# A change to a kernel

A Trainium2 kernel in raw Bass. Each change is traced through the code before it is run; then its result is given, and at the end why.

## The inputs

From the reference program:

~~~python
D_MODEL = 1024
BATCH = 1
SEQ = 1024
DEPTH = 1
CHUNK = 64
Q_BLOCK = 128
EPS = 1e-6
MIX_WIDTH = D_MODEL
SB_HEAD_DIM = 64
SB_HEADS = (MIX_WIDTH // 2) // SB_HEAD_DIM
SB_WIDTH = SB_HEADS * SB_HEAD_DIM
MLA_V = 64
MLA_HEADS = (MIX_WIDTH - SB_WIDTH) // MLA_V
MLA_WIDTH = MLA_HEADS * MLA_V
MLA_NOPE = 64
MLA_ROPE = 32
MLA_Q_RANK = 384
MLA_KV_RANK = 256
ROPE_THETA = 10000.0
IN_SPLITS = (SB_WIDTH, SB_WIDTH, SB_WIDTH, MLA_Q_RANK, MLA_KV_RANK, MLA_ROPE)
IN_WIDTH = sum(IN_SPLITS)
MEM_TOKENS = 256
MEM_HEADS = 4
MEM_HEAD_DIM = D_MODEL // MEM_HEADS
N_GROUPS = 4
EXPERTS_PER_GROUP = 4
N_EXPERTS = N_GROUPS * EXPERTS_PER_GROUP
EXPERT_TOP_K = 2
EXPERT_FF = 512
kernel_name = "hybrid_stickbreak_mla_mem_hmoe_layer"
~~~

The reference program's inputs, by name, type and shape:

~~~text
x: float32 [1, 1024, 1024]
mem: float32 [1, 256, 1024]
positions: int32 [1, 1024]
norm_mix_g: float32 [1024]
w_in: float32 [1024, 2208]
mla_q_norm_g: float32 [384]
w_uq: float32 [384, 768]
mla_kv_norm_g: float32 [256]
w_ukv: float32 [256, 1024]
mla_qn_g: float32 [64]
mla_qr_g: float32 [32]
mla_kn_g: float32 [64]
mla_kr_g: float32 [32]
sb_out_g: float32 [512]
mla_out_g: float32 [512]
w_o: float32 [1024, 1024]
norm_mem_g: float32 [1024]
mem_src_g: float32 [1024]
w_mq: float32 [1024, 1024]
w_mkv: float32 [1024, 2048]
mem_qhead_g: float32 [256]
mem_khead_g: float32 [256]
w_mo: float32 [1024, 1024]
norm_moe_g: float32 [1024]
w_group: float32 [1024, 4]
b_group: float32 [4]
w_router: float32 [1024, 16]
b_router: float32 [16]
w_gate: float32 [16, 1024, 512]
w_up: float32 [16, 1024, 512]
w_down: float32 [16, 512, 1024]
~~~

## The kernel

This version passes the check below. Parts that the changes do not touch are left out, as marked.

~~~python
import math
import numpy as np
import concourse.bass as bass
from concourse import mybir
from contextlib import ExitStack
F32 = mybir.dt.float32
F32R = mybir.dt.float32r
BF16 = mybir.dt.bfloat16
I32 = mybir.dt.int32
ACT = mybir.ActivationFunctionType
ALU = mybir.AluOpType
AX = mybir.AxisListType
P = 128
SEQ, DM, MEM = 1024, 1024, 256
T, DC, MT = SEQ // P, DM // P, MEM // P
EPS = 1e-6
HEADS, HD = 8, 64
PAIRS = HEADS // 2
NOPE, ROPE = 64, 32
QK = NOPE + ROPE
HALF = ROPE // 2
QR, KVR = 384, 256
SBW = HEADS * HD
MLA0 = 3 * SBW
MLAW = QR + KVR + ROPE
THETA = 10000.0
MH, MHD = 4, 256
NG, EG = 4, 4
# ... lines 29 to 34 stand in the diff
SLOTS = (2 * SEQ) // P + NE
TAB = SLOTS + 2
PARTS = 4
BIG = 64.0
# ... lines 39 to 48 left out
def blocks(kind, u):
    return GRP * (UNITS[kind][u][1] + 1)
GROUPS = (("w_v", 2 * SBW, SBW), ("w_q", 0, SBW), ("w_k", SBW, SBW), ("w_cq", MLA0, QR), ("w_ckv", MLA0 + QR, KVR + ROPE),
          ("w_mk0", 0, 512), ("w_mk1", 512, 512), ("w_mv0", 1024, 512), ("w_mv1", 1536, 512))
IN_GROUPS = 5
# ... lines 54 to 58 left out
ORDER = [*range(T)]
FIRST = {"sb": 1, "mla": 0}
def row(kind, n):
    u, k = divmod(n, ROWS)
    return u, (k // 2 + FIRST[kind]) % GRP, k % 2
ROW_STEPS = {("sb", 8): {-1: (0, 1), 0: (2,), 2: (3,), 3: (4,), 4: (5,), 5: (6,), 6: (7,)},
             ("sb", 4): {-1: (0, 1), 0: (2, 3), 1: (4, 5), 2: (6, 7)},
             ("mla", 8): {j: (j,) for j in range(8)},
             ("mla", 4): {j: (2 * j, 2 * j + 1) for j in range(4)}}
SCORE_STEPS = {("sb", 8): {0: (2, 3), 3: (4, 5), 5: (6, 7)},
               ("sb", 4): {0: (2, 3), 1: (4, 5), 2: (6, 7)},
               ("mla", 8): {j: (j + 1,) for j in range(1, 7)},
# ... lines 71 to 76 stand in the diff
        for half in range(n):
            rounds.append(((kind, key, half), engine))
    for t in range(T):
        add("x", t, "dve")
# ... lines 81 to 87 left out
        add("ckv", i, "act", 1)
    for m in range(MT):
        add("mk", m, "act")
    for u in range(N_UNITS):
# ... lines 92 to 104 stand in the diff
    for j in range(T - 1):
        add("mqT", j, "act")
        add("hT", j + 1, "dve")
        if j >= 1:
# ... lines 109 to 119 left out
def moe_layer(nc, x, mem, positions, norm_mix_g, w_in, mla_q_norm_g, w_uq, mla_kv_norm_g, w_ukv,
# ... lines 121 to 123 left out
    ROUNDS = transposition_rounds()
    ROUND = {key: i for i, (key, _) in enumerate(ROUNDS)}
    LAST = {(kind, u): ROUND[kind, u, blocks(kind, u) - 1, 1] for kind in ("sb", "mla") for u in range(N_UNITS)}
    EMPTIED = []
    seen = {"act": 0, "dve": 0}
    for _, engine in ROUNDS:
        seen[engine] += 1
        EMPTIED.append((engine, seen[engine]))
# ... lines 132 to 136 left out
    with ctx:
# ... lines 138 to 142 left out
        arena = small("arena", [P, ARENA])
        base = nc.sbuf_base - 4 * ARENA
        def over(name, dt, at, *dims):
            assert at + math.prod(dims) <= ARENA
            return nc.alloc_sbuf_tensor_at(name, [P, *dims], dt, offset=base + 4 * at)
        psum = ctx.enter_context(nc.psum_tensor("psum", [P, 8, 512], F32))
        def cut(at, *dims):
            n = math.prod(dims)
            assert at + n <= ARENA
            v = arena[:, at:at + n]
            if len(dims) == 2:
                v = v.rearrange("p (a b) -> p a b", a=dims[0])
            elif len(dims) == 3:
                v = v.rearrange("p (a b c) -> p a b c", a=dims[0], b=dims[1])
            return v
# ... lines 158 to 165 left out
        for g, (name, _, n) in enumerate(GROUPS):
            at = 24576 if g % 2 else 16384
            w_raw.append(cut(at, DC, n))
            w_split.append((over(name + "_high", F32R, at + DC * n, DC, n), over(name + "_rest", F32R, at, DC, n)))
# ... lines 170 to 177 left out
        qT = cut(32768, PAIRS, SEQ)
        kT = cut(36864, PAIRS, SEQ)
        v_sb = cut(40960, T, SBW)
        cT = cut(45056, 5, SEQ)
        f_sb = cut(0, 3, SEQ)
        g_sb = cut(3072, 3, SEQ)
        def row_buffers(kind, first, second):
            bufs = {}
            for b, at in ((0, first), (1, second)):
                for r in range(GRP):
                    n = P * (GRP + r + 1)
                    if b == 0 or not last_row(kind, r):
                        for a in range(2):
                            bufs[r, a, b] = cut(at, n)
                            at += n
            def at_row(u, r, a):
                return bufs[r, a, 0 if last_row(kind, r) else u % 2]
# ... lines 195 to 198 left out
        mqT_h = cut(16384, HEADS, SEQ)
        mkT_h = cut(24576, HEADS, SEQ)
        v_mla = cut(32768, T, SBW)
        w_q = cut(12288, 3, HEADS * QK)
        w_kv = ((cut(14592, 512), cut(15104, 512)), (cut(15616, 512), junk[:, 0:512]))
        sq_q = cut(36864, 2, HEADS, QK)
        sq_k = cut(38400, 2, HEADS, NOPE)
# ... lines 206 to 211 stand in the diff
        wmq_raw = over("w_mq_raw", F32, 24576, DC, DM)
        wmq_split = (over("w_mq_high", F32R, 32768, DC, DM), over("w_mq_rest", F32R, 24576, DC, DM))
        mvo_raw = over("mvo_raw", F32, 0, DC, DM)
        mvo_split = (over("mvo_high", F32R, 16384, DC, DM), over("mvo_rest", F32R, 0, DC, DM))
# ... lines 216 to 252 left out
        before = small("before", [P, P])
        ones = small("ones", [P, P])
        cos = small("cos", [P, T, HALF])
        sin = small("sin", [P, T, HALF])
# ... lines 257 to 262 left out
        invf = small("invf", [P, HALF])
# ... lines 264 to 273 left out
        crst = small("crst", [P, 3 * T])
# ... lines 275 to 342 left out
        s_t = sem("transposition_bank_full")
        s_te = {"act": sem("transposition_bank_emptied_by_act"), "dve": sem("transposition_bank_emptied_by_dve")}
# ... lines 345 to 360 left out
        s_o = sem("sb_output_copied")
        s_wuq = sem("w_uq_loaded")
        s_cr = sem("mla_down_rstd")
        s_red = sem("mla_squares_summed")
        s_p3 = sem("mla_up_product")
        s_q3 = sem("mla_up_copied")
        s_qkf = sem("mla_heads_ready")
        s_ms = sem("mla_scores_full")
        s_nb = sem("mla_maximum_ready")
        s_e = sem("mla_exp_ready")
        s_pn = sem("mla_probabilities_ready")
        s_mpv = sem("mla_value_product")
        s_mo = sem("mla_output_copied")
# ... lines 374 to 443 left out
        s_dve = sem("dve_own")
# ... lines 445 to 449 left out
        def bank(i):
            return psum[:, i, :]
# ... lines 452 to 454 left out
            return bank((6, 7, 0, 1)[n % 4])
        def copied(m):
            engine = COPIED_BY[PRODUCTS[m][0]]
# ... lines 458 to 463 stand in the diff
                return slice(t * P, (t + 1) * P)
            def load_tile(n):
                if n >= XIN:
                    sp.wait_ge(s_t, ROUND[("x", n - XIN, 1)] + 1)
# ... lines 468 to 489 left out
            with nc.allow_non_contiguous_dma(reason="small gain vectors laid along the partitions"):
                for dst, src in ((gmh[:, 0:2], mem_qhead_g.rearrange("(c p) -> p c", p=P)),
# ... lines 492 to 494 left out
                                 (gk96[0:NOPE, 0:1], mla_kn_g.rearrange("(p c) -> p c", c=1)),
                                 (gq96[:, NOPE:QK], mla_qr_g.partition_broadcast(P)),
                                 (gk96[0:NOPE, 1:2], mla_qn_g.rearrange("(p c) -> p c", c=1)),
                                 (gk96[:, NOPE:QK], mla_kr_g.partition_broadcast(P)),
# ... lines 499 to 519 left out
            sp.wait_ge(s_te["act"], EMPTIED[ROUND[("mk", 1, 1)]][1])
# ... lines 521 to 525 left out
                sp.dma_start(mvo_dram[:, DM * c:DM * (c + 1)], mvo0[:, c, :]).then_inc(s_vspill, 16)
            sp.wait_ge(s_vspill, 16 * DC)
            sp.wait_ge(s_pr, len(PRODUCTS))
            sp.dma_start(w_q, chunks(w_uq, 0, HEADS * QK)).then_inc(s_wuq, 16)
            for k in range(2):
                for half in range(2):
                    sp.dma_start(w_kv[k][half], w_ukv[rows(k), 512 * half:512 * half + 512]).then_inc(s_wuq, 16)
            sp.wait_ge(s_o, N_UNITS)
            sp.dma_start(wo_raw[:, :, :], chunks(w_o, 0, DM)).then_inc(s_wo, 16)
            for h in range(HEADS):
                sp.wait_ge(s_ms, ROWS * (PAIRS + h // 2 + 1))
                sp.dma_start(wmq_raw[:, h, :], w_mq[rows(h), :]).then_inc(s_wmq[h], 16)
            def load_x(j):
                sp.dma_start(x_in[:, j % 2, :], x2[rows(ORDER[j]), :]).then_inc(s_x[j % 2], 16)
            sp.wait_ge(s_mo, N_UNITS)
# ... lines 541 to 587 left out
        def _(pool):
# ... lines 589 to 624 left out
            pool.wait_ge(s_qkf, T)
# ... lines 626 to 666 left out
        def _(act):
# ... lines 668 to 671 left out
            def empty(key, dst, src):
                i = ROUND[key]
                act.wait_ge(s_t, i + 1)
# ... lines 675 to 688 left out
            def input_high(key, dst):
                for half in range(2):
                    i = ROUND[(*key, half)]
                    act.wait_ge(s_t, i + 1)
# ... lines 693 to 719 left out
            def down_turned(kind, i):
                j = ROUND[(kind, i, 0)]
                act.wait_ge(s_t, j + 1)
                first, n = (0, 3) if kind == "cq" else (3, 2)
                for c in range(n):
                    do(act.activation(cT[:, first + c, i * P:(i + 1) * P], bank(j % 2)[:, c * P:(c + 1) * P], ACT.Copy,
                                      scale=gcq[:, first + c:first + c + 1]), s_te["act"] if c == n - 1 else None)
# ... lines 727 to 805 left out
            for dst, src in ((sin, rtmp[:, 0, :]), (cos, rtmp[:, 1, :])):
                do(act.activation(dst[:, :, :].rearrange("p a b -> p (a b)"), src, ACT.Sin), s_rot)
            weight_high(8)
            def mem_key_turned(m):
                for half in range(2):
                    j = ROUND[("mk", m, half)]
                    act.wait_ge(s_t, j + 1)
                    src = bank(j % 2).rearrange("p (h c m) -> p h c m", h=2, c=2)
                    for c in range(2):
                        do(act.activation(mkT0[:, 4 * half + c:4 * half + 4:2, m * P:(m + 1) * P], src[:, :, c, :], ACT.Copy,
                                          scale=gmh[:, c:c + 1]), s_te["act"] if c else None)
# ... lines 817 to 820 left out
            def take(n):
                u, r, a = row("sb", n)
                L = P * (GRP * UNITS["sb"][u][1] + r + 1)
                src = pair(1 + a)[:, 0:L]
                act.wait_ge(s_s, n + 1)
                if n >= 3:
                    act.wait_ge(s_w, n - 2)
                do(act.activation(f_sb[:, n % 3, 0:L], src, ACT.Sigmoid, scale=-(HD ** -0.5)), s_f)
# ... lines 829 to 835 stand in the diff
                empty((kind, u, j, a), bufs[:, k % 4, lo:512], bank(i % 2)[:, lo:512])
            def mvo_taken(n):
                act.wait_ge(s_pr, FIRST_OF[MO] + n + 1)
                do(act.activation(mvo0[:, n // 2, 512 * (n % 2):512 * (n % 2) + 512], mvo_bank(n), ACT.Copy), s_pc["act"])
            def attention(kind, bufs, s_done, one):
                for n in range(ROWS):
                    one(n)
# ... lines 843 to 848 stand in the diff
                for u in range(N_UNITS):
                    more = u + 1 < N_UNITS
                    plan = ROW_STEPS[kind, blocks(kind, u)]
                    if kind == "sb" and u == 0:
                        act.wait_ge(s_spill, 16)
                    for j in range(-1, blocks(kind, u)):
                        if j >= 0:
                            for a in range(2):
# ... lines 857 to 862 stand in the diff
                            c = 2 * (u - PAIRS) + (j == 5)
                            do(act.activation(wo_split[0][:, c, :], wo_raw[:, c, :], ACT.Copy, scale=gmix[:, c:c + 1]), s_woh)
            attention("sb", wT_sb, s_pv, take)
            act.wait_ge(s_cr, 2)
            def up_turned(kind, i):
                for half in range(2):
                    j = ROUND[(kind, i, half)]
                    act.wait_ge(s_t, j + 1)
# ... lines 871 to 903 stand in the diff
                u, r, a = row("mla", n)
                L = P * (GRP * UNITS["mla"][u][1] + r + 1)
                act.wait_ge(s_nb, n + 1)
                before_ = u - 1 if last_row("mla", r) else u - 2
                if before_ >= 0:
# ... lines 909 to 915 stand in the diff
                for half in range(2):
                    i = ROUND[(*key2, half)]
                    act.wait_ge(s_t, i + 1)
                    do(act.activation(dst[:, 4 * half:4 * half + 4, :].rearrange("p a b -> p (a b)"), bank(i % 2), ACT.Copy),
                       sem_ if sem_ is not None else s_te["act"])
            def tile_of(j):
                return slice(ORDER[j] * P, (ORDER[j] + 1) * P)
            def mean_square_of(j, to, sem_):
                do(act.activation(junk_b[:, 0:DM].rearrange("p (a b) -> p a b", a=DC), mixT[:, :, tile_of(j)],
                                  ACT.Square, scale=DM ** -0.5, accum_out=to), sem_)
                do.settle()
            def high(s, part, used, steps=range(PARTS)):
# ... lines 928 to 931 left out
                for c in steps:
                    k = slice(n * c, n * c + n)
                    act.activation(split[part][0][:, k, :], stage[part][:, k, :], ACT.Copy).then_inc(s_hi[part], 1)
            act.wait_ge(s_t, LAST["mla", N_UNITS - 1] + 1)
            act.wait_ge(s_pos, 32)
            for j in range(T):
                act.wait_ge(s_mo, PAIRS if j < T - GRP else N_UNITS)
                if j >= 2:
                    act.wait_ge(s_om, 2 * (j - 1))
                do(act.activation(mix_split[0][:, j % 2, :, :], mixT[:, :, tile_of(j)], ACT.Copy), s_mxh)
                if j >= 1:
                    act.wait_ge(s_msq, j)
                do(act.activation(mix_sq, mixT[:, :, tile_of(j)], ACT.Square), s_mxq)
                if j == 0:
                    act.wait_ge(s_mpv, prod_count("mla", N_UNITS - 1))
# ... lines 947 to 950 left out
                do(act.activation(wmq_split[0][:, j, :], wmq_raw[:, j, :], ACT.Copy, scale=ghq[:, j:j + 1]), s_wqh)
# ... lines 952 to 954 left out
            def query_squares(j):
                act.wait_ge(s_mq, j + 1)
                for h in range(MH):
                    do(act.activation(junk_b[:, 0:MHD], pair(1)[:, MHD * h:MHD * (h + 1)], ACT.Square,
                                      scale=MHD ** -0.5, accum_out=m4[:, h:h + 1]))
# ... lines 960 to 962 left out
                do(act.activation(mq_sb, pair(1), ACT.Copy), s_mqo)
            wide(("hT", 0), h1T[0], s_hth1)
            for c in range(DC):
                act.wait_ge(s_mvo[c // 2], 16)
                do(act.activation(mvo_split[0][:, c, :], mvo_raw[:, c, :], ACT.Copy), s_mvh)
# ... lines 968 to 973 left out
            for j in range(T - 1):
                if j >= 2:
                    act.wait_ge(s_t, ROUND[("router", j - 2, 0)] + 1)
# ... lines 977 to 986 left out
            act.wait_ge(s_t, ROUND[("router", T - 3, 0)] + 1)
# ... lines 988 to 1002 left out
            act.wait_ge(s_t, ROUND[("router", T - 2, 0)] + 1)
# ... lines 1004 to 1011 left out
            def rows_high(s):
                for half in range(2):
                    act.wait_ge(s_xt, 2 * s + 1 + half)
                    act.activation(xT[0][:, 4 * half:4 * half + 4, :].rearrange("p a b -> p (a b)"), bank(half),
                                   ACT.Copy).then_inc(s_xh, 1)
# ... lines 1017 to 1023 left out
            with act.Fori(0, n_slots) as s:
# ... lines 1025 to 1027 left out
                for half in range(2):
                    act.wait_ge(s_ht, 2 * s + 1 + half)
                    act.activation(hTe[0][:, 2 * half:2 * half + 2, :].rearrange("p a b -> p (a b)"),
                                   bank(5 - 2 * half)[:, 0:2 * P], ACT.Copy).then_inc(s_hth, 1)
# ... lines 1032 to 1037 left out
                for half in range(2):
                    act.activation(ysb[:, 512 * half:512 * half + 512], bank(6 + half), ACT.Copy).then_inc(s_yo, 1)
                high(s + 1, 1, None, (1, 2, 3))
        @block.vector
        def _(dve):
# ... lines 1043 to 1063 left out
            def rotate(v, cos_, sin_):
                n = v.shape[1]
                a, b = v[:, :, 0:HALF], v[:, :, HALF:ROPE]
                t0, t1, t2 = (rtmp[:, i, 0:n * HALF].rearrange("p (a b) -> p a b", a=n) for i in range(3))
                do(dve.tensor_tensor(t0, a, cos_, ALU.mult))
                do(dve.tensor_tensor(t1, b, sin_, ALU.mult))
                one(dve.tensor_tensor(t2, a, sin_, ALU.mult))
                do(dve.tensor_tensor(a, t0, t1, ALU.subtract))
                one(dve.tensor_tensor(b, b, cos_, ALU.mult))
                one(dve.tensor_tensor(b, b, t2, ALU.add))
# ... lines 1074 to 1163 left out
            do(dve.memset(gk96[NOPE:QK, 0:1], 1.0))
            do(dve.tensor_tensor(gk96[0:NOPE, 0:1], gk96[0:NOPE, 0:1], gk96[0:NOPE, 1:2], ALU.mult))
# ... lines 1166 to 1169 left out
            for j in range(MT):
                c = slice(3 * T + MH * j, 3 * T + MH * j + MH)
                kv = k_raw[:, j, :].rearrange("p (a b) -> p a b", a=MH)
                do(dve.tensor_tensor(kv, kv, rst[:, c].unsqueeze(2).to_broadcast([P, MH, MHD]), ALU.mult), s_mkn)
            one(dve.tensor_copy(crst[:, :], rst[:, 0:3 * T]), s_cr)
# ... lines 1175 to 1182 left out
            one(dve.tensor_tensor(kr_all, kr_all, crst[:, 2 * T:3 * T].unsqueeze(2).to_broadcast([P, T, ROPE]), ALU.mult))
            one(dve.tensor_tensor(kr_all, kr_all, gk96[:, NOPE:QK].unsqueeze(1).to_broadcast([P, T, ROPE]), ALU.mult))
            rotate(kr_all, cos[:, :, :], sin[:, :, :])
# ... lines 1186 to 1192 left out
            for n in range(ROWS * N_UNITS):
                u, r, a = row("sb", n)
                L = P * (GRP * UNITS["sb"][u][1] + r + 1)
                dve.wait_ge(s_fm, n + 1)
                one(dve.tensor_tensor_scan(fall[:, a, SEQ - L:SEQ][:, ::-1], f_sb[:, n % 3, 0:L][:, ::-1],
                                           tiny.to_broadcast([P, L]), 1.0, ALU.mult, ALU.add))
                dve.wait_ge(s_gm, n + 1)
                before_ = u - 1 if last_row("sb", r) else u - 2
                if n == ROWS:
                    dve.wait_ge(s_pr, len(PRODUCTS))
                if before_ >= 0:
                    dve.wait_ge(s_t, LAST["sb", before_] + 1)
                do(dve.tensor_tensor(w_row(u, r, a)[:, 0:L], g_sb[:, n % 3, 0:L],
                                     fall[:, a, SEQ - L + 1:SEQ + 1], ALU.mult), s_w)
                if u >= 2 and n % ROWS == 1:
                    if u == 2:
                        dve.wait_ge(s_vspill, 16 * DC)
# ... lines 1210 to 1225 stand in the diff
                do(dve.tensor_tensor(qf[:, :, 0:NOPE], qf[:, :, 0:NOPE], spread(8, NOPE), ALU.mult))
# ... lines 1227 to 1239 stand in the diff
                do(dve.tensor_scalar(nb[:, n % 4:n % 4 + 1], mx[:, n % 4:n % 4 + 1], -(QK ** -0.5), None, ALU.mult), s_nb)
            def scale_rows(n):
                u, r, a = row("mla", n)
# ... lines 1243 to 1249 stand in the diff
                    dve.wait_ge(s_woh, c + 1)
                    do(dve.scalar_tensor_tensor(out=wo_split[1][:, c, :], in0=wo_raw[:, c, :], scalar=gmix[:, c:c + 1],
                                                in1=wo_split[0][:, c, :].bitcast(F32), op0=ALU.mult, op1=ALU.subtract), s_wol)
            for n in range(ROWS * N_UNITS):
                maximum(n)
                if n % ROWS >= 1:
# ... lines 1256 to 1261 stand in the diff
                    w_o_rest(n // ROWS - 2)
            w_o_rest(N_UNITS - 2)
            out_rows("mla", N_UNITS - 2, s_mpv, s_mo, 4)
            w_o_rest(N_UNITS - 1)
            def rest(s, part, steps):
                n = (DC if part < 2 else FC) // PARTS
                for c in steps:
                    k = slice(n * c, n * c + n)
# ... lines 1270 to 1274 left out
            def tile_of(j):
                return slice(ORDER[j] * P, (ORDER[j] + 1) * P)
# ... lines 1277 to 1283 left out
            def part_bank(n):
                return pair(1 + n % 3).rearrange("p (a b) -> p a b", a=DC)
            mix_rest(0)
            out_rows("mla", N_UNITS - 1, s_mpv, s_mo, 4)
            mixed_squares(0)
            mix_rest(1)
            for j in range(T):
                i_ = ROUND["stats", j, 0]
                dve.wait_ge(s_t, i_ + 1)
                one(dve.tensor_scalar(st2[:, :], bank(i_ % 2)[:, 0:2], 1.0 / SBW, EPS, ALU.mult, ALU.add), s_te["dve"])
# ... lines 1294 to 1327 left out
            def moe_input(j):
# ... lines 1329 to 1331 left out
                if j + 1 < T:
                    dve.wait_ge(s_t, ROUND[("mqT", j + 1, 1)] + 1)
# ... lines 1334 to 1338 left out
            def logits(j):
                i = ROUND[("router", j, 0)]
                dve.wait_ge(s_t, i + 1)
# ... lines 1342 to 1442 left out
            dve.wait_ge(s_t, j + 1)
# ... lines 1444 to 1528 left out
        def _(pe):
            def begin(key):
                i = ROUND[key]
                if i >= 2:
                    engine, count = EMPTIED[i - 2]
                    pe.wait_ge(s_te[engine], count)
                return bank(i % 2)
            def turn(key, blocks):
                dst = begin(key)
                at = 0
                for src in blocks:
                    rows = src.shape[-1]
                    mm = pe.transpose(dst[0:rows, at:at + P], src, ident[:, :])
                    at += P
                mm.then_inc(s_t, 1)
            def product(dst, pairs_, sem_=None):
                n = len(pairs_)
                for i, (a, b) in enumerate(pairs_):
                    mm = pe.matmul(dst, a, b, start=(i == 0), stop=(i == n - 1))
                if sem_ is not None:
                    mm.then_inc(sem_, 1)
            def halves(pair_, lhs, rhs, sem_, n=DC):
# ... lines 1551 to 1553 left out
            def split_product(dst, n, lhs, rhs, sem_=None, ks=None, ready=None):
                for k in (range(n) if ks is None else ks):
                    if ready is not None:
                        pe.wait_ge(s_wl, ready + k + 1)
                    for i, (a, b) in enumerate(((0, 0), (0, 1), (1, 0))):
                        mm = pe.matmul(dst, lhs(a, k), rhs(b, k), start=(k == 0 and i == 0), stop=(k == n - 1 and i == 2))
                if sem_ is not None:
                    mm.then_inc(sem_, 1)
            def project(g, i, ks=range(DC)):
# ... lines 1563 to 1575 left out
                else:
                    rows_ = hn if g < IN_GROUPS else mn
# ... lines 1578 to 1591 left out
            def x_split(t):
                pe.wait_ge(s_te["dve"], EMPTIED[ROUND[("x", t, 1)]][1])
# ... lines 1594 to 1610 left out
            def mem_split(m):
                pe.wait_ge(s_te["dve"], EMPTIED[ROUND[("mem", m, 1)]][1])
            for i in range(T):
                project(4, i)
                if i == T - 1:
                    break
# ... lines 1617 to 1639 left out
            def mvo_product(n):
# ... lines 1641 to 1645 left out
                product(mvo_bank(n), [(mvT[:, 2 * h + k, t * P:(t + 1) * P], wmo_sb[:, h % 3, k, 512 * half:512 * half + 512])
                                      for k in range(2)], s_pr)
            def attention(kind, rows, bufs, s_full, s_free, s_ready, s_prod, s_copied, scores, value, between):
                def weigh(u, j):
                    p, g = UNITS[kind][u]
                    lo = P * max(0, j - GRP * g)
                    i = ROUND[kind, u, j, 1]
# ... lines 1653 to 1660 stand in the diff
                    p, g = UNITS[kind][u]
                    rows_ = [(ROWS * u + k, *row(kind, ROWS * u + k)[1:]) for k in ks]
# ... lines 1663 to 1673 stand in the diff
                    if u < N_UNITS:
                        for group in ([ks] if kind == "sb" else [(k,) for k in ks]):
                            score(u, group)
                for k in range(0, ROWS, 2):
# ... lines 1678 to 1680 left out
                for u in range(N_UNITS):
                    g, nj = UNITS[kind][u][1], blocks(kind, u)
                    pe.wait_ge(s_ready, ROWS * (u + 1))
                    for j in range(nj):
                        r0 = max(0, j - GRP * g)
                        for a in range(2):
                            dst = begin((kind, u, j, a))
                            for r in range(r0, GRP):
                                mm = pe.transpose(dst[:, r * P:(r + 1) * P], rows(u, r, a)[:, j * P:(j + 1) * P], ident[:, :])
                            mm.then_inc(s_t, 1)
                        if j >= 1:
# ... lines 1692 to 1697 stand in the diff
                    else:
                        scores_at(u + 2, (0,))
                        weigh(u, nj - 1)
                        scores_at(u + 2, (1,))
            for m in (FIRST_OF[2] - 1, FIRST_OF[7] - 1, FIRST_OF[MO] - 1):
                pe.wait_ge(*copied(m))
            pe.wait_ge(s_te["act"], EMPTIED[ROUND[("mk", MT - 1, 1)]][1])
# ... lines 1705 to 1709 left out
            half_of = lambda a: slice(HD * a, HD * a + HD)
            attention("sb", w_row, wT_sb, s_s, s_g, s_w, s_pv, s_o,
                      lambda p, a, t: (qT[half_of(a), p, t * P:(t + 1) * P], lambda b, e: kT[half_of(a), p, b:e]),
                      lambda p, a, j: v_sb[:, j, P * p + HD * a:P * p + HD * a + HD], mvo_quarter)
            pe.wait_ge(s_o, N_UNITS)
            pe.wait_ge(s_g, 8 * HEADS)
            pe.wait_ge(s_wuq, 80)
            def turn_up(kind, i):
# ... lines 1718 to 1757 stand in the diff
                        pe.wait_ge(ready, k + 1)
                    for i, (a, b) in enumerate(((0, 0), (0, 1), (1, 0))):
                        mm = pe.matmul(dst, lhs[a][:, k, :], w[b][:, k, cols], start=(k == ks[0] and k % n == 0 and i == 0),
                                       stop=(k % n == n - 1 and i == 2))
                if sem_ is not None:
                    mm.then_inc(sem_, 1)
            first, second = slice(0, 512), slice(512, 1024)
            pe.wait_ge(s_e, 8 * HEADS)
            for j in range(T):
                pe.wait_ge(s_mxl, j + 1)
                lhs = [mix_split[a][:, j % 2, :, :] for a in range(2)]
                for part in range(2):
                    n = 2 * j + part
                    if n == 2:
                        pe.wait_ge(s_mo, N_UNITS)
                    if n >= 3:
                        pe.wait_ge(s_h1, n - 2)
                    for half in range(2):
                        split_half(bank(2 * (1 + n % 3) + half), 4, lhs, wo_split, (first, second)[half],
                                   range(4 * part, 4 * part + 4), s_om if half else None,
                                   s_wol if j == 0 and half == 0 else None)
                    if part == 0:
                        pe.wait_ge(s_msq, j + 1)
                        dst = begin(("stats", j, 0))
                        for c in range(2):
                            product(dst[:, c:c + 1], [(mix_sum[:, c, :], ones[:, 0:1])], s_t if c else None)
            def turn_tile(kind, j):
                at = slice(ORDER[j] * P, (ORDER[j] + 1) * P)
                for half in range(2):
                    turn((kind, j, half), [mixT[:, 4 * half + c, at] for c in range(4)])
            def split_done(kind, j, half):
                pe.wait_ge(s_te["dve"], EMPTIED[ROUND[(kind, j, half)]][1])
            def whole(pair_, lhs, w, sem_, kind, j, ready=None, last=range(4, DC)):
                split_done(kind, j, 0)
                split_half(bank(2 * pair_), DC, lhs, w, first, range(4), None, ready)
                split_done(kind, j, 1)
                split_half(bank(2 * pair_), DC, lhs, w, first, range(4, DC), None, ready)
                split_half(bank(2 * pair_ + 1), DC, lhs, w, second, range(4))
                if last:
                    split_half(bank(2 * pair_ + 1), DC, lhs, w, second, last, sem_)
            def route(j):
                dst = begin(("router", j, 0))
                for half in range(2):
                    pe.wait_ge(s_te["act"], EMPTIED[ROUND[("tT", j, half)]][1])
                    for k in range(4 * half, 4 * half + 4):
                        mm = pe.matmul(dst[:, 0:NG + NE], tT[:, k, :], wr[:, k, :], start=(k == 0), stop=(k == DC - 1))
                mm.then_inc(s_t, 1)
# ... lines 1805 to 1811 left out
            def memory_scores(j):
# ... lines 1813 to 1816 left out
                pe.wait_ge(s_te["act"], EMPTIED[ROUND[("mqT", j, 1)]][1])
# ... lines 1818 to 1858 left out
            at = slice(ORDER[T - 1] * P, (ORDER[T - 1] + 1) * P)
# ... lines 1860 to 1866 left out
            for t in range(T):
                mm = pe.matmul(dst[:, (t + 1) * NE:(T + 1) * NE].rearrange("p (t e) -> p t e", e=NE), ones_r,
                               marks[:, t, :].unsqueeze(1).to_broadcast([P, T - t, NE]), start=False, stop=(t == T - 1))
            mm.then_inc(s_t, 1)
            for c in range(2 * T):
                if c % (T // 2) == 0:
                    pe.wait_ge(s_ab, c // (T // 2) + 1)
                mm = pe.matmul(bank(6)[:, 0:TAB], onehot[:, c, :], token_at[:, c, :], start=(c == 0), stop=(c == 2 * T - 1))
            mm.then_inc(s_tab, 1)
            def share_table(cs):
                for c in cs:
                    mm = pe.matmul(bank(7)[:, 0:2 * TAB], onehot[:, c, :], share_at[:, c, :, :].rearrange("p a s -> p (a s)"),
                                   start=(c == 0), stop=(c == 2 * T - 1))
                return mm
            def rows_in(s):
                pe.wait_ge(s_xg, 16 * s + 16)
                for half in range(2):
                    for c in range(4):
                        at = (4 * half + c) * P
                        mm = pe.transpose(bank(half)[:, c * P:(c + 1) * P], xg[:, at:at + P], ident[:, :])
                    mm.then_inc(s_xt, 1)
# ... lines 1888 to 1891 left out
            pe.wait_ge(s_te["dve"], EMPTIED[ROUND[("rank", 0, 0)]][1])
# ... lines 1893 to 1896 left out
            with pe.Fori(0, n_slots) as s:
# ... lines 1898 to 1910 left out
                for half in range(2):
                    pe.wait_ge(s_h, 2 * s + 1 + half)
                    for c in range(2):
                        at = (2 * half + c) * P
                        mm = pe.transpose(bank(5 - 2 * half)[:, c * P:(c + 1) * P], hrow[:, at:at + P], ident[:, :])
                    mm.then_inc(s_ht, 1)
# ... lines 1917 to 1946 left out
~~~

## The check

Each version is built for the chip and then run in the instruction-level simulator with its race detector on. The run must end, and the outputs must be finite and agree with the reference within bounds. A version can fail by a data race, a semaphore race, a deadlock, NaN or inf, wrong values, a read of memory that it has not written, or a refusal by the build. The simulator fills memory that was never written with NaN and refuses most reads of bytes that still belong to an earlier tile.

## Change 1, to the kernel above

~~~diff
--- before.py
+++ after.py
@@ -29,6 +29,7 @@
 NE, FF = NG * EG, 512
 FC = FF // P
 GRP = 4
+UP_FIRST = 6
 UNITS = {"sb": [(p, g) for g in (1, 0) for p in range(PAIRS)], "mla": [(p, g) for g in (0, 1) for p in range(PAIRS)]}
 N_UNITS = 2 * PAIRS
 ROWS = 2 * GRP
@@ -71,6 +72,10 @@
                ("mla", 4): {j: (2 * j, 2 * j + 1) for j in range(1, 4)}}
 def last_row(kind, r):
     return r == (FIRST[kind] + GRP - 1) % GRP
+def late_heads(u, j):
+    return (("kf", "qf")[j - 1], UP_FIRST - 1 + u) if u <= T - UP_FIRST and j in (1, 2) else None
+def round_number(kind, u, j, a):
+    return sum(2 * blocks(kind, v) for v in range(u)) + 2 * j + a
 def transposition_rounds():
     rounds = []
     def add(kind, key, engine, n=2):
@@ -92,13 +97,15 @@
         for j in range(blocks("sb", u)):
             for a in range(2):
                 rounds.append((("sb", u, j, a), "act"))
-    for i in range(T):
+    for i in range(UP_FIRST - 1):
         add("kf", i, "act")
         add("qf", i, "act")
     for u in range(N_UNITS):
         for j in range(blocks("mla", u)):
             for a in range(2):
                 rounds.append((("mla", u, j, a), "act"))
+            if late_heads(u, j):
+                add(*late_heads(u, j), "act")
     for j in range(T):
         add("stats", j, "dve", 1)
     add("hT", 0, "dve")
@@ -206,6 +213,19 @@
         qfs = (cut(41216, HEADS, QK), cut(41984, HEADS, QK), cut(39424, HEADS, QK))
         kfs = (cut(42752, HEADS, QK), cut(43520, HEADS, QK), cut(40192, HEADS, QK))
         p_row = row_buffers("mla", 36864, 43520)
+        p_short = {}
+        at = 44288
+        for r in range(GRP):
+            for b in range(2):
+                for a in range(2):
+                    n = P * (r + 1)
+                    if r == 0 and b == 0:
+                        p_short[r, a, b] = cut(40960 + n * a, n)
+                    elif not (b and last_row("mla", r)):
+                        p_short[r, a, b] = cut(at, n)
+                        at += n
+        def probs_of(u, r, a):
+            return p_row(u, r, a) if u >= PAIRS else p_short[r, a, 0 if last_row("mla", r) else u % 2]
         pT_sb = cut(48128, 4, 512)
         wo_raw = over("w_o_raw", F32, 0, DC, DM)
         wo_split = (over("w_o_high", F32R, 16384, DC, DM), over("w_o_rest", F32R, 0, DC, DM))
@@ -458,6 +478,8 @@
             return s_pc[engine], sum(COPIED_BY[g] == engine for g, _ in PRODUCTS[:m + 1])
         def pair(i):
             return psum[:, 2 * i:2 * i + 2, :].rearrange("p a b -> p (a b)")
+        def scores_of(kind, u, a):
+            return bank(2 + a) if kind == "mla" and u < PAIRS else pair(1 + a)
         @block.sync
         def _(sp):
             def rows(t):
@@ -829,7 +851,7 @@
                 do(act.activation(g_sb[:, n % 3, 0:L], src, ACT.Sigmoid, scale=HD ** -0.5), s_g)
             def spread(kind, bufs, u, j, a, s_done):
                 i = ROUND[kind, u, j, a]
-                k = i - ROUND[kind, 0, 0, 0]
+                k = round_number(kind, u, j, a)
                 lo = P * max(0, j - GRP * UNITS[kind][u][1])
                 if k >= 4:
                     act.wait_ge(s_done, k - 3)
@@ -843,6 +865,14 @@
                     if kind == "sb" and n >= 1:
                         mvo_taken(2 * n - 2)
                         mvo_taken(2 * n - 1)
+                    if kind == "mla" and n in (1, 5):
+                        latent_kv_taken(UP_FIRST + n // 4)
+                    if kind == "mla" and n in (3, 7):
+                        if n == 3:
+                            up_turned("kf", GRP)
+                        latent_q_taken(UP_FIRST + n // 4)
+                        if n == 3:
+                            up_turned("qf", GRP)
                 if kind == "sb":
                     for i in (2 * DC - 2, 2 * DC - 1):
                         mvo_taken(i)
@@ -857,6 +887,8 @@
                                 spread(kind, bufs, u, j, a, s_done)
                         for k in plan.get(j, ()) if more else ():
                             one(ROWS * (u + 1) + k)
+                        if kind == "mla" and late_heads(u, j):
+                            up_turned(*late_heads(u, j))
                         if kind == "mla" and u >= PAIRS and j in (2, 5):
                             if u == PAIRS and j == 2:
                                 act.wait_ge(s_wo, 16)
@@ -871,33 +903,35 @@
                     do(act.activation((mkT_h if kind == "kf" else mqT_h)[0:QK, 4 * half:4 * half + 4, i * P:(i + 1) * P],
                                       bank(j % 2)[0:QK, :].rearrange("p (a b) -> p a b", a=4), ACT.Copy,
                                       scale=gk96[0:QK, 0:1] if kind == "kf" else 1.0), s_te["act"])
-            for i in range(T + 2):
-                if i < T:
-                    rq, rkv = crst[:, i:i + 1], crst[:, T + i:T + i + 1]
-                    qf, kf = qfs[i % 3], kfs[i % 3]
-                    act.wait_ge(s_p3, 2 * i + 1)
-                    if i >= 2:
-                        act.wait_ge(s_red, i - 1)
-                    if i >= 3:
-                        act.wait_ge(s_t, ROUND[("kf", i - 3, 1)] + 1)
-                    for half in range(2):
-                        hs = slice(4 * half, 4 * half + 4)
-                        kv = bank(6 + half).rearrange("p (a b) -> p a b", a=4)
-                        do(act.activation(sq_k[:, i % 2, hs, :], kv[:, :, 0:NOPE], ACT.Square, scale=rkv))
-                        do(act.activation(kf[:, hs, 0:NOPE], kv[:, :, 0:NOPE], ACT.Copy, scale=rkv))
-                        do(act.activation(v_mla[:, i, 4 * half * HD:(4 * half + 4) * HD].rearrange("p (a b) -> p a b", a=4),
-                                          kv[:, :, NOPE:NOPE + HD], ACT.Copy, scale=rkv), s_q3 if half else None)
+            def latent_kv_taken(i):
+                rkv, kf = crst[:, T + i:T + i + 1], kfs[i % 3]
+                act.wait_ge(s_p3, 2 * i + 1)
+                if i >= 2:
+                    act.wait_ge(s_red, i - 1)
+                if i >= 3:
+                    act.wait_ge(s_t, ROUND[("kf", i - 3, 1)] + 1)
+                for half in range(2):
+                    hs = slice(4 * half, 4 * half + 4)
+                    kv = bank(6 + half).rearrange("p (a b) -> p a b", a=4)
+                    do(act.activation(sq_k[:, i % 2, hs, :], kv[:, :, 0:NOPE], ACT.Square, scale=rkv))
+                    do(act.activation(kf[:, hs, 0:NOPE], kv[:, :, 0:NOPE], ACT.Copy, scale=rkv))
+                    do(act.activation(v_mla[:, i, 4 * half * HD:(4 * half + 4) * HD].rearrange("p (a b) -> p a b", a=4),
+                                      kv[:, :, NOPE:NOPE + HD], ACT.Copy, scale=rkv), s_q3 if half else None)
+            def latent_q_taken(i):
+                rq, qf = crst[:, i:i + 1], qfs[i % 3]
+                act.wait_ge(s_p3, 2 * i + 2)
+                if i >= 3:
+                    act.wait_ge(s_t, ROUND[("qf", i - 3, 1)] + 1)
+                for half in range(2):
+                    hs = slice(4 * half, 4 * half + 4)
+                    src = bank(4 + half)[:, 0:4 * QK].rearrange("p (a b) -> p a b", a=4)
+                    do(act.activation(sq_q[:, i % 2, hs, :], src, ACT.Square, scale=rq))
+                    do(act.activation(qf[:, hs, :], src, ACT.Copy, scale=rq), s_q3 if half else None)
+            for i in range(UP_FIRST):
+                latent_kv_taken(i)
                 if i >= 2:
                     up_turned("kf", i - 2)
-                if i < T:
-                    act.wait_ge(s_p3, 2 * i + 2)
-                    if i >= 3:
-                        act.wait_ge(s_t, ROUND[("qf", i - 3, 1)] + 1)
-                    for half in range(2):
-                        hs = slice(4 * half, 4 * half + 4)
-                        src = bank(4 + half)[:, 0:4 * QK].rearrange("p (a b) -> p a b", a=4)
-                        do(act.activation(sq_q[:, i % 2, hs, :], src, ACT.Square, scale=rq))
-                        do(act.activation(qf[:, hs, :], src, ACT.Copy, scale=rq), s_q3 if half else None)
+                latent_q_taken(i)
                 if i >= 2:
                     up_turned("qf", i - 2)
             def exps(n):
@@ -909,7 +943,7 @@
                     act.wait_ge(s_t, LAST["mla", before_] + 1)
                 if n >= 4:
                     act.wait_ge(s_pn, n - 3)
-                do(act.activation(p_row(u, r, a)[:, 0:L], pair(1 + a)[:, 0:L], ACT.Exp, scale=QK ** -0.5,
+                do(act.activation(probs_of(u, r, a)[:, 0:L], scores_of("mla", u, a)[:, 0:L], ACT.Exp, scale=QK ** -0.5,
                                   bias=nb[:, n % 4:n % 4 + 1], accum_out=rs[:, n % 4:n % 4 + 1]), s_e)
             attention("mla", pT_sb, s_mpv, exps)
             def wide(key2, dst, sem_=None):
@@ -1210,16 +1244,18 @@
                     out_rows("sb", u - 2, s_pv, s_o, 0)
             for u in range(N_UNITS - 2, N_UNITS):
                 out_rows("sb", u, s_pv, s_o, 0)
-            for t in range(T):
+            def head_squares(t):
                 dve.wait_ge(s_q3, 2 * t + 2)
-                qf, kf = qfs[t % 3], kfs[t % 3]
                 do(dve.tensor_reduce(mst[:, 8:16], sq_q[:, t % 2, :, 0:NOPE], AX.X, ALU.add))
                 do(dve.tensor_reduce(mst[:, 16:24], sq_q[:, t % 2, :, NOPE:QK], AX.X, ALU.add))
                 one(dve.tensor_reduce(mst[:, 24:32], sq_k[:, t % 2, :, :], AX.X, ALU.add), s_red)
+            def head_roots():
                 do(dve.tensor_scalar(mst[:, 8:16], mst[:, 8:16], 1.0 / NOPE, EPS, ALU.mult, ALU.add))
                 do(dve.tensor_scalar(mst[:, 16:24], mst[:, 16:24], 1.0 / ROPE, EPS, ALU.mult, ALU.add))
                 one(dve.tensor_scalar(mst[:, 24:32], mst[:, 24:32], 1.0 / NOPE, EPS, ALU.mult, ALU.add))
                 rsqrt(rst[:, 8:32], mst[:, 8:32])
+            def heads_normed(t):
+                qf, kf = qfs[t % 3], kfs[t % 3]
                 def spread(c, n):
                     return rst[:, c:c + HEADS].unsqueeze(2).to_broadcast([P, HEADS, n])
                 rope = qf[:, :, NOPE:QK]
@@ -1227,13 +1263,20 @@
                 do(dve.tensor_tensor(kf[:, :, 0:NOPE], kf[:, :, 0:NOPE], spread(24, NOPE), ALU.mult))
                 one(dve.tensor_tensor(rope, rope, spread(16, ROPE), ALU.mult))
                 one(dve.tensor_tensor(rope, rope, gq96[:, NOPE:QK].unsqueeze(1).to_broadcast([P, HEADS, ROPE]), ALU.mult))
-                rotate(rope, cos[:, t, :].unsqueeze(1).to_broadcast([P, HEADS, HALF]),
+            def heads_rotated(t):
+                qf, kf = qfs[t % 3], kfs[t % 3]
+                rotate(qf[:, :, NOPE:QK], cos[:, t, :].unsqueeze(1).to_broadcast([P, HEADS, HALF]),
                        sin[:, t, :].unsqueeze(1).to_broadcast([P, HEADS, HALF]))
                 do(dve.tensor_copy(kf[:, :, NOPE:QK], kr_all[:, t, :].unsqueeze(1).to_broadcast([P, HEADS, ROPE])), s_qkf)
+            for t in range(UP_FIRST - 1):
+                head_squares(t)
+                head_roots()
+                heads_normed(t)
+                heads_rotated(t)
             def maximum(n):
                 u, r, a = row("mla", n)
                 L = P * (GRP * UNITS["mla"][u][1] + r + 1)
-                src = pair(1 + a)
+                src = scores_of("mla", u, a)
                 dve.wait_ge(s_ms, n + 1)
                 one(dve.memset(src[0:64, L - 64:L], -1e30))
                 one(dve.tensor_reduce(mx[:, n % 4:n % 4 + 1], src[:, 0:L], AX.X, ALU.max))
@@ -1243,7 +1286,7 @@
                 L = P * (GRP * UNITS["mla"][u][1] + r + 1)
                 dve.wait_ge(s_e, n + 1)
                 one(dve.reciprocal(ri[:, n % 4:n % 4 + 1], rs[:, n % 4:n % 4 + 1]))
-                probs = p_row(u, r, a)[:, 0:L]
+                probs = probs_of(u, r, a)[:, 0:L]
                 do(dve.tensor_scalar(probs, probs, ri[:, n % 4:n % 4 + 1], None, ALU.mult), s_pn)
             def w_o_rest(u):
                 for c in range(2 * (u - PAIRS), 2 * (u - PAIRS) + 2):
@@ -1256,6 +1299,16 @@
                     scale_rows(n - 1)
                 if n % ROWS == ROWS - 1:
                     scale_rows(n)
+                late = UP_FIRST - 1 + n // ROWS
+                if late < T:
+                    if n % ROWS == 1:
+                        head_squares(late)
+                    if n % ROWS == 3:
+                        head_roots()
+                    if n % ROWS == 5:
+                        heads_normed(late)
+                    if n % ROWS == 7:
+                        heads_rotated(late)
                 if n >= 2 * ROWS and n % ROWS == 1:
                     out_rows("mla", n // ROWS - 2, s_mpv, s_mo, 4)
                 if n >= ROWS * (PAIRS + 2) and n % ROWS == 3:
@@ -1653,8 +1706,10 @@
                     pe.wait_ge(s_te["act"], EMPTIED[i][1])
                     if j == 0 and u >= 2:
                         pe.wait_ge(s_copied, u - 1)
+                    if kind == "mla" and j == 0 and u < 2:
+                        pe.wait_ge(s_q3, 2 * T - 1)
                     for a in range(2):
-                        k = ROUND[kind, u, j, a] - ROUND[kind, 0, 0, 0]
+                        k = round_number(kind, u, j, a)
                         pe.matmul(bank(6 + u % 2)[HD * a:HD * a + HD, lo:512], value(p, a, j), bufs[:, k % 4, lo:512],
                                   start=(j == 0), stop=(j == GRP * g + 3)).then_inc(s_prod, 1)
                 def score(u, ks):
@@ -1663,11 +1718,15 @@
                     L = P * (GRP * g + rows_[0][1] + 1)
                     if rows_[-1][0] >= 2:
                         pe.wait_ge(s_free, rows_[-1][0] - 1)
+                    if kind == "mla" and rows_[0][0] == ROWS * PAIRS:
+                        pe.wait_ge(s_free, ROWS * PAIRS)
+                        pe.wait_ge(s_q3, 2 * T)
+                        pe.wait_ge(s_te["act"], EMPTIED[ROUND[("qf", T - 1, 1)]][1])
                     for at in range(0, L, 512):
                         for n, r, a in rows_:
                             end = min(L, at + 512)
                             lhs, rhs = scores(p, a, GRP * g + r)
-                            mm = pe.matmul(pair(1 + a)[:, at:end], lhs, rhs(at, end), start=True, stop=True)
+                            mm = pe.matmul(scores_of(kind, u, a)[:, at:end], lhs, rhs(at, end), start=True, stop=True)
                             if end == L:
                                 mm.then_inc(s_full, 1)
                 def scores_at(u, ks):
@@ -1692,6 +1751,10 @@
                             weigh(u, j - 1)
                         if j in SCORE_STEPS[kind, nj]:
                             scores_at(u + 1, SCORE_STEPS[kind, nj][j])
+                        if kind == "mla" and late_heads(u, j):
+                            which, i = late_heads(u, j)
+                            pe.wait_ge(s_qkf, i + 1)
+                            turn_up(which, i)
                     if kind == "sb":
                         scores_at(u + 2, (0, 1))
                         weigh(u, nj - 1)
@@ -1718,40 +1781,43 @@
                 src = (qfs if kind == "qf" else kfs)[i % 3]
                 for half in range(2):
                     turn((kind, i, half), [src[:, 4 * half + c, :] for c in range(4)])
-            for i in range(T + 2):
+            def latent_kv(i):
                 at = slice(i * P, (i + 1) * P)
-                if i < T:
-                    if i >= 1:
-                        pe.wait_ge(s_q3, 2 * i - 1)
-                    for half in range(2):
-                        product(bank(6 + half), [(cT[:, 3 + k, at], w_kv[k][half]) for k in range(2)],
-                                s_p3 if half else None)
-                if i == T + 1:
-                    break
+                if i >= 1:
+                    pe.wait_ge(s_q3, 2 * i - 1)
+                for half in range(2):
+                    product(bank(6 + half), [(cT[:, 3 + k, at], w_kv[k][half]) for k in range(2)], s_p3 if half else None)
+            def latent_q(i):
+                at = slice(i * P, (i + 1) * P)
+                if i >= 1:
+                    pe.wait_ge(s_q3, 2 * i)
+                for half in range(2):
+                    product(bank(4 + half)[:, 0:4 * QK],
+                            [(cT[:, k, at], w_q[:, k, 4 * QK * half:4 * QK * (half + 1)]) for k in range(3)],
+                            s_p3 if half else None)
+            for i in range(UP_FIRST):
+                latent_kv(i)
                 if i >= 2:
                     pe.wait_ge(s_qkf, i - 1)
                     turn_up("kf", i - 2)
-                if i < T:
-                    if i >= 1:
-                        pe.wait_ge(s_q3, 2 * i)
-                    for half in range(2):
-                        product(bank(4 + half)[:, 0:4 * QK],
-                                [(cT[:, k, at], w_q[:, k, 4 * QK * half:4 * QK * (half + 1)]) for k in range(3)],
-                                s_p3 if half else None)
+                latent_q(i)
                 if i >= 2:
                     turn_up("qf", i - 2)
-            def last_tile(i):
-                if i == 0:
-                    pe.wait_ge(s_qkf, T)
-                    turn_up("kf", T - 1)
-                    turn_up("qf", T - 1)
-                if i == 3:
-                    pe.wait_ge(s_te["act"], EMPTIED[ROUND[("qf", T - 1, 1)]][1])
-            pe.wait_ge(s_q3, 2 * T)
+            def last_tiles(step):
+                i = UP_FIRST + step // 2
+                if step % 2 == 0:
+                    latent_kv(i)
+                    return
+                if step == 1:
+                    pe.wait_ge(s_qkf, GRP + 1)
+                    turn_up("kf", GRP)
+                latent_q(i)
+                if step == 1:
+                    turn_up("qf", GRP)
             pe.wait_ge(s_te["act"], EMPTIED[ROUND[("qf", GRP - 1, 1)]][1])
-            attention("mla", p_row, pT_sb, s_ms, s_e, s_pn, s_mpv, s_mo,
+            attention("mla", probs_of, pT_sb, s_ms, s_e, s_pn, s_mpv, s_mo,
                       lambda p, a, t: (mqT_h[0:QK, 2 * p + a, t * P:(t + 1) * P], lambda b, e: mkT_h[0:QK, 2 * p + a, b:e]),
-                      lambda p, a, j: v_mla[:, j, P * p + HD * a:P * p + HD * a + HD], last_tile)
+                      lambda p, a, j: v_mla[:, j, P * p + HD * a:P * p + HD * a + HD], last_tiles)
             def split_half(dst, n, lhs, w, cols, ks, sem_=None, ready=None):
                 for k in ks:
                     if ready is not None:
~~~

### Trace

1. Hunks in order.
- `UP_FIRST = 6`, `late_heads`, `round_number`: kf/qf turns of tiles 5, 6, 7 move into MLA units 0, 1, 2 at j = 1, 2.
- `transposition_rounds`: `range(5)` first, late rounds inserted afterwards.
- `p_short`, `probs_of`: probability rows for units 0 to 3, at arena 40960 and from 44288.
- `scores_of`: MLA units 0 to 3 score into banks 2 and 3.
- `spread`, `weigh`: ring index k from `round_number`.
- ACT `attention`: takes of latent tiles 6 and 7 after rows 1, 3, 5, 7; late `up_turned`.
- ACT loop split into `latent_kv_taken` and `latent_q_taken`; `exps` uses the new buffers.
- DVE loop split into `head_squares`, `head_roots`, `heads_normed`, `heads_rotated`; tiles 5 to 7 run among the maxima.
- PE: waits on `s_q3` in `weigh` and `score`; late turns; `latent_kv`, `latent_q`, `last_tiles`.

2. Round numbering. Units 0 to 3 have 4 blocks, so 8 rounds each. `round_number("mla", 1, 0, 0)` = 8 and unit 4 starts at 32. Late kf/qf rounds are not counted, and `s_prod` counts only weigh products, so `act.wait_ge(s_done, k - 3)` still matches. For "sb", the rounds are contiguous and the value equals the old difference. Late rounds are listed after (0,1,1) and (0,2,1). PE turns them after the block's transposes and ACT empties them after that block's `spread` and rows. The two orders agree.

3. Could the late heads deadlock? At u = 0, j = 1, PE waits for `s_qkf` 6. DVE gives it in `heads_rotated(5)` at n = 7, which needs only rows 0 to 7. At u = 1 it needs 7, given at n = 15; unit 1's rows are scored and exponentiated by the end of unit 0 (`ROW_STEPS["mla", 4]` plans ACT's rows 0 to 7 over j = 0 to 3). At u = 2 it needs 8, given at n = 23, with unit 2's rows handled by the end of unit 1. `latent_kv_taken(7)` waits for `s_red` 6, given by `head_squares(5)` at n = 1. No cycle appears.

4. PSUM banks. Latent kv uses banks 6 and 7, latent q banks 4 and 5, turns banks 0 and 1. MLA score rows with L at most 512 fit in banks 2 and 3. Before the first weigh into bank 6 or 7, `pe.wait_ge(s_q3, 2 * T - 1)` = 15 covers kv tile 7's take. Before unit 4 uses `pair(2)`, `s_q3` 16 covers banks 4 and 5, and `s_free` 32 covers the old scores. These sites close.

5. Arena layout of `p_short` (4-byte words). Row r has n = 128(r+1).
- r=0: b=0 at 40960, 41088; b=1 at 44288, 44416.
- r=1: b=0 at 44544, 44800; b=1 at 45056, 45312.
- r=2: b=0 at 45568, 45952; b=1 at 46336, 46720.
- r=3: b=0 only (`last_row`), at 47104, 47616, ending at 48128.

`pT_sb` starts at 48128, and `kfs[1]` ends at 43520 + 768 = 44288. Slot 40960..41216 lies between `kfs[2]` (ends 40960) and `qfs[0]` (41216). The buffers are disjoint from the head tiles.

6. Is `cT` still live there? `cT = cut(45056, 5, SEQ)` covers 45056..50176. `latent_q(i)` reads `cT[:, k, at]` for k = 0, 1, 2.
- Tile 6: 45824..45952, 46848..46976, 47872..48000.
- Tile 7: 45952..46080, 46976..47104, 48000..48128.

The old code finished all tiles and waited for `s_q3` 2T before attention. Now tiles 6 and 7 are read inside it.

7. ACT's unit 0 sequence: `row("mla", n)` gives r = n // 2, a = n % 2, with b = 0 throughout.
- n = 4 writes 45568..45952, which touches tile 6's k = 0. ACT ran `latent_q_taken(6)` after n = 3, which waits for `s_p3` 14, so that read is over. This one is closed.
- n = 5 writes 45952..46336, which contains tile 7's k = 0 piece, 45952..46080. `latent_q_taken(7)` with `s_p3` 16 comes only after n = 7. Nothing on ACT before exps(5) waits for `latent_q(7)`.
- n = 7 writes 47616..48128, which contains tile 7's k = 2 piece, 48000..48128. It too precedes `latent_q_taken(7)`.

8. Does PE order its read before those writes? `latent_q(7)` is `last_tiles(3)`; its only entry wait is `s_q3` 14, given after row 3. The call site of `between` is left out, so both placements are examined.
- Called after rows 6 and 7 are scored: row 7's score waits for `s_free` 6, so exps(5) has already replaced 128 words of tile 7's latent. exps(7) needs `s_nb` 8, which needs `s_ms` 8, signalled before `latent_q(7)`. Hence exps(7) and the read of 48000..48128 run with nothing between them.
- Called before rows 6 and 7: exps(7) would follow the read, but exps(5) depends only on rows 4 and 5, signalled earlier, and is unordered with the read of 45952..46080.

Either way some pair is unordered. The Trainium skill's overview states that engines are independent and synchronise only through semaphores, so a likely timing is no protection. DVE's `scale_rows(5)` also writes the same slot.

9. Does `latent_kv(7)` share the fault? It reads 48896..49152 and 49920..50176, inside `pT_sb`. The first `spread` on ACT follows `latent_kv_taken(7)`, which waits for `s_p3` 15. That closes it.

10. Reuse at unit 4. `p_row` first-buffer rows span 36864..43520. Unit 4's scores wait for the last qf turn to be emptied, covering head tiles and squares, and exps waits for `LAST` of unit 2, or unit 3 for r = 3. Unit 5's second buffers at 43520..48128 wait for `LAST` of unit 3. These close.

11. Weighing. No deadlock or illegal operand was found. The fault met first is arena 45952..46080 and 48000..48128: tile 7's down-projected latent is overwritten by probability rows while `latent_q(7)` has yet to read it or is reading it. Wrong values would also follow in the first placement, but an unordered write/read pair exists in both, and the race detector is expected to report it during the run. The forecast is a data race between ACT's `exps` and PE's `latent_q(7)`.

Verdict before the run: it fails with a data race (chance of passing: 4 in 100).

### Result

The version failed with a data race.

~~~text
RaceCondition: Single-core race (core 0)
WRITE(arena) without proper synchronization with prior op READ(arena) which is PE instruction #2062, but this WRITE is only synchronized with PE instructions through #2057.
Prior Instruction I-8766 :  PE Matmult out=[dt.float32@psum_set+2560:[[4096, 128], [1, 384]]] in=[dt.float32@arena_set+12672:[[50720, 128], [1, 384]], dt.float32@arena_set+45952:[[50720, 128], [1, 128]]] start_tensor_calc=True stop_tensor_calc=False tile_size=(128, 128) tile_position=(0, 0) 
Current Instruction I-4321 : DVE TensorScalarPtr wait:S[dve_own]>=342 out=[dt.float32@arena_set+45952:[[50720, 128], [1, 384]]] in=[dt.float32@arena_set+45952:[[50720, 128], [1, 384]], dt.float32@ri_set+1:[[4, 128], [1, 1]]] op0=AluOpType.mult reverse0=False op1=AluOpType.bypass reverse1=False apply_transpose=False is_tensor_scalar_addr=False is_scalar_tensor_tensor=False is_tensor_tensor_scan=False negate_second_output=False  update:S[mla_probabilities_ready]++1
~~~

## Trying a fix

Steps 7 and 8 found this fault: the read is `latent_q(7)`, half 1, k = 0; DVE's write is `scale_rows(5)` in `p_short[2, 1, 0]`. Unit 0's buffers must avoid tile 7; an ACT wait could deadlock against `s_free` 6, so the layout is mended.

~~~diff
--- before.py
+++ after.py
@@ -215,14 +215,12 @@
         p_row = row_buffers("mla", 36864, 43520)
         p_short = {}
+        for a in range(2):
+            p_short[0, a, 0] = cut(40960 + P * a, P)
         at = 44288
-        for r in range(GRP):
-            for b in range(2):
-                for a in range(2):
-                    n = P * (r + 1)
-                    if r == 0 and b == 0:
-                        p_short[r, a, b] = cut(40960 + n * a, n)
-                    elif not (b and last_row("mla", r)):
-                        p_short[r, a, b] = cut(at, n)
-                        at += n
+        for r, a, b in ((1, 0, 0), (1, 1, 0), (2, 0, 0), (2, 1, 0), (1, 0, 1), (1, 1, 1), (3, 0, 0),
+                        (2, 0, 1), (2, 1, 1), (3, 1, 0), (0, 0, 1), (0, 1, 1)):
+            n = P * (r + 1)
+            p_short[r, a, b] = cut(at, n)
+            at += n
         def probs_of(u, r, a):
             return p_row(u, r, a) if u >= PAIRS else p_short[r, a, 0 if last_row("mla", r) else u % 2]
~~~

Unit 0 now uses 44288..45568, 46080..46592 and 47360..47872, clear of the latent q pieces of tiles 6 and 7. The pieces lie under b = 1 buffers, first written in unit 1, after `latent_q_taken(7)` waited for `s_p3` 16. The total still ends at 48128, and no wait is added, so no new deadlock arises. What remains is a fault in the late heads or left-out lines that this race hid. Chance of passing: 85 in 100.

The patched version passed the check.

The pass bears out the layout cure on the simulator; the patched version was not run on a chip. The patch adds no wait and gives up no overlap. The forecast's list of unit 0's ranges omits 40960..41216, which the r = 0 buffers keep; they lie below `cT`, so its conclusion stands. The deadlock that the try names for an ACT wait rests on row 7's score coming before `latent_q(7)`, which the left-out call of `between` decides, and no run tested it.

## Why change 1 failed

The deciding rule comes from the message: a write must be ordered after a prior read of its bytes. Before the change, PE finished every latent product and waited for `s_q3` 2T before attention, which protected `cT`. The message rules out the placement before rows 6 and 7, as shown below. In step 8's other placement row 7's score waits for `s_free` 6 ahead of `latent_q(7)`, so `exps(5)` has overwritten the latent before PE reads it, and ordering the reported pair alone would leave wrong operands. A chip would be harmed too (not run): the Trainium skill's overview calls unsynchronised access to one memory a real hazard.

The trace in hindsight. The forecast of a data race was right. Steps 6 to 8 decided it, and step 8 also names `scale_rows(5)`, the reported writer. The summary in step 11 puts ACT's `exps` in its place; the message pairs DVE with PE.

One step holds a false number. Step 9 says `latent_kv(7)` "reads 48896..49152 and 49920..50176"; tile 7 alone reads 49024..49152 and 50048..50176. Its closing line still holds.

Step 8 rested on the left-out call of `between`. DVE reaches `scale_rows(5)` only after `maximum(6)` has waited for `s_ms` 7, which PE gives with row 6's score. Had `latent_q(7)` come before rows 6 and 7, the reported pair would have been ordered. The numbering #2057 to #2062 fits a call after both rows. The second collision, `exps(7)` over 48000..48128, is absent from the patched version as well, because that row now lies at 47360..47872.

To carry over. When producer work is postponed into a phase that reuses its inputs' memory, list the bytes the postponed reads still need, and show for each new writer on every engine either that it uses other bytes or that it is ordered after those reads.
